# A change to a kernel

A Trainium2 kernel in raw Bass. Each change is traced through the code before it is run; then its result is given, and at the end why.

## The inputs

From the reference program:

~~~python
D_MODEL = 1024
BATCH = 1
SEQ = 1024
DEPTH = 2
N_EVEN = (DEPTH + 1) // 2
N_ODD = DEPTH // 2
LRU_WIDTH = 512
LRU_BLOCKS = 8
LRU_BLOCK = LRU_WIDTH // LRU_BLOCKS
LRU_CONV = 4
LRU_C = 8.0
MLA_HEADS = 8
Q_LORA = 256
KV_LORA = 128
QK_NOPE = 64
QK_ROPE = 32
V_HEAD = 64
ROPE_THETA = 10000.0
Q_BLOCK = 128
EVEN_IN = 2 * LRU_WIDTH + Q_LORA + KV_LORA + QK_ROPE
EVEN_MIX = LRU_WIDTH + MLA_HEADS * V_HEAD
M_HEADS = 4
M_QK = 128
M_V = 256
M_CHUNK = 64
GATE_CAP = 15.0
ODD_IN = 2 * M_HEADS * M_QK + 2 * M_HEADS * M_V + 2 * M_HEADS
ODD_MIX = M_HEADS * M_V
D_FF = 2816
FFN_CONV = 3
EPS = 1e-6
kernel_name = "hybrid_rglru_mla_mlstm_convffn"
~~~

The reference program's inputs, by name, type and shape:

~~~text
x: float32 [1, 1024, 1024]
positions: int32 [1, 1024]
e_norm_g: float32 [1, 1024]
e_w_in: float32 [1, 1024, 1440]
e_lru_conv_w: float32 [1, 4, 512]
e_lru_conv_b: float32 [1, 512]
e_lru_w_a: float32 [1, 8, 64, 64]
e_lru_b_a: float32 [1, 8, 64]
e_lru_w_x: float32 [1, 8, 64, 64]
e_lru_b_x: float32 [1, 8, 64]
e_lru_lambda: float32 [1, 512]
e_q_norm_g: float32 [1, 256]
e_w_qb: float32 [1, 256, 768]
e_kv_norm_g: float32 [1, 128]
e_w_kvb: float32 [1, 128, 1024]
e_w_out: float32 [1, 1024, 1024]
o_norm_g: float32 [1, 1024]
o_w_in: float32 [1, 1024, 3080]
o_b_igate: float32 [1, 4]
o_b_fgate: float32 [1, 4]
o_out_norm_g: float32 [1, 1024]
o_w_out: float32 [1, 1024, 1024]
f_norm_g: float32 [2, 1024]
f_w_up: float32 [2, 1024, 5632]
f_conv_w: float32 [2, 3, 5632]
f_conv_b: float32 [2, 5632]
f_w_down: float32 [2, 2816, 1024]
final_norm_g: float32 [1024]
~~~

## The kernel

This version passes the check below. Parts that the changes do not touch are left out, as marked.

~~~python
from contextlib import ExitStack
import numpy as np
import concourse.bass as bass
from concourse import mybir
ALU = mybir.AluOpType
ACT = mybir.ActivationFunctionType
F32 = mybir.dt.float32
F32R = mybir.dt.float32r
I32 = mybir.dt.int32
AX_X = mybir.AxisListType.X
P = 128
D = 1024
S = 1024
HALF = 512
KT = D // P
TT = S // P
EPS = 1e-6
LRU_W = 512
LRU_T = LRU_W // P
Q_LORA = 256
KV_LORA = 128
HEADS = 8
NOPE, ROPE, VH = 64, 32, 64
# ... lines 24 to 29 left out
FT = D_FF // P
FG = FT // 2
RING = 4
STAGE = 2
T_L0_OUT = 2 * LRU_T + 4
# ... lines 35 to 40 left out
TILES = T_FFN1 + 3 * FT
# ... lines 42 to 49 left out
C_ID, C_ONE, C_TRI, C_MASKQ, C_MASKS, C_ROPE = 0, P, 2 * P, 3 * P, 4 * P, 5 * P
NCON = 5 * P + 8
TWO_PI = 2.0 * np.pi
RED1 = 6.28125
RED2 = float(np.float32(np.floor((TWO_PI - RED1) * 2 ** 18) / 2 ** 18))
RED3 = float(TWO_PI - RED1 - RED2)
MAGIC = 12582912.0
SIN_MAX = 3.1415925
BIG = 1e30
class Chain:
    def __init__(self, eng, sem):
        self.eng, self.sem, self.n, self.shift = eng, sem, 0, 0
    def link(self, ins):
        ins.then_inc(self.sem, 1)
        self.n += 1
        self.eng.wait_ge(self.sem, self.shift + self.n)
    def add(self, ins):
        ins.then_inc(self.sem, 1)
        self.n += 1
        return self.n
    def wait(self, n):
        self.eng.wait_ge(self.sem, self.shift + n)
    def enter(self, i, per):
        self.shift, self.start, self.per = i * per, self.n, per
    def leave(self, count):
        assert self.n - self.start == self.per, (self.n - self.start, self.per)
        self.n += self.per * (count - 1)
        self.shift = 0
def build(nc, wt, xt, pos, par, con, wqb, wkvb, wlru, wg, spill, out):
    with ExitStack() as ctx:
# ... lines 80 to 82 left out
        def sem(name):
            if name not in sems:
                sems[name] = ctx.enter_context(nc.semaphore(name))
            return sems[name]
# ... lines 87 to 89 left out
        KB = 1024
# ... lines 91 to 97 left out
        ahi = at("ahi", 40 * KB, [P, KT, S], F32R)
        alo = at("alo", 72 * KB, [P, KT, S], F32R)
        c0 = 104 * KB
        cons = at("cons", c0, [P, NCON])
# ... lines 102 to 120 left out
        ylru = at("ylru", sh + 16 * KB, [P, LRU_T, S])
# ... lines 122 to 126 left out
        vtok = at("vtok", sh, [P, TT, HEADS * VH])
# ... lines 128 to 132 left out
        lat = at("lat", x0, [P, 3, S])
        posi = at("posi", x0, [P, S], I32)
        kpe = at("kpe", x0 + 12 * KB, [P, S])
        tab = at("tab", x0 + 16 * KB, [P, S])
        wqb_s = at("wqb_s", x0 + 20 * KB, [P, 2, 1024])
        wlru_s = at("wlru_s", x0 + 20 * KB, [P, LRU_T, 2 * P])
        wlfix = at("wlfix", x0 + 24 * KB, [P, 2, 2 * P])
        wkvb_s = at("wkvb_s", x0 + 28 * KB, [P, 1024])
        wh = at("wh", x0 + 32 * KB, [P, 2, 3 * P])
# ... lines 142 to 201 left out
        ps = psum("ps", [P, 8, HALF])
        halves = [slice(s * HALF, (s + 1) * HALF) for s in range(2)]
        w_landed = [sem(f"w_landed{n}") for n in range(STAGE)]
        w_hi, w_ready, w_used = sem("w_hi"), sem("w_ready"), sem("w_used")
# ... lines 206 to 210 left out
        def _(sp):
            sp.dma_start(pars[:], par).then_inc(sem("pars_in"), 16)
            def load(t, n, round_):
                if n is not None:
                    sp.wait_ge(w_ready, n)
                sp.dma_start(stage[:, round_, :], wt[bass.ds(t * P, P), :]).then_inc(w_landed[round_], 16)
# ... lines 217 to 223 left out
            sp.dma_start(posi[64:128, :], pos[64:128, :]).then_inc(sem("pos_in"), 16)
            with sp.Fori(1, TILES // STAGE) as i:
                for r in range(STAGE):
                    load(i * STAGE + r, (i - 1) * STAGE + r + 1, r)
# ... lines 228 to 234 left out
        def _(pool):
            def split(r, landed, hi_count, used):
                slot, st = r % RING, r % STAGE
                pool.wait_ge(w_landed[st], landed)
                if used is not None:
                    pool.wait_ge(w_used, used)
                nc.gpsimd.tensor_tensor(whi[:, slot, :], stage[:, st, :], one_col.to_broadcast([P, 1024]),
                                        ALU.mult).then_inc(w_hi, 1)
                rest(r, hi_count)
            def rest(r, hi_count):
                slot, st = r % RING, r % STAGE
                pool.wait_ge(w_hi, hi_count)
                nc.gpsimd.tensor_tensor(wlo[:, slot, :], stage[:, st, :], whi[:, slot, :].bitcast(F32),
# ... lines 248 to 277 stand in the diff
        norms = ["n0", "nk", "nq", "F0n", "n1", "F1n", "nf"]
        small_norms = {"nk": 1, "nq": 2}
        norm_banks = {"n0": (6, 7), "nk": (2, 3), "nq": (4, 5), "F0n": (6, 7), "n1": (1, 4), "F1n": (6, 7),
                      "nf": (1, 4)}
# ... lines 282 to 296 left out
        def pe_sums(pe, name, s, squares):
            bank = norm_banks[name][s]
            def add(src, first, last):
# ... lines 300 to 303 left out
            if name in small_norms:
                for k in range(small_norms[name]):
                    pe.wait_ge(sem("norm_sq"), sq_count(name, k, s))
                    mm = add(squares[:, k, :], k == 0, k == small_norms[name] - 1)
            else:
                pe.wait_ge(sem("norm_acc"), acc_count(name, KT - 2, s))
                add(acc, True, False)
                pe.wait_ge(sem("norm_sq"), sq_count(name, KT - 1, s))
                mm = add(squares[:, (KT - 1) % 2, :], False, True)
# ... lines 313 to 342 left out
        def dve_accumulate(dve, name, k, s):
# ... lines 344 to 346 left out
            nc.vector.tensor_tensor(acc[:, halves[s]], (sq[:, 0, :] if k == 1 else acc)[:, halves[s]],
                                    sq[:, k % 2, halves[s]], ALU.add).then_inc(sem("norm_acc"), 1)
# ... lines 349 to 355 left out
        def dve_norm(dve, ch, name, gain):
            work = [(n % KT, halves[n // KT]) for n in range(2 * KT)]
            def lo(n):
                k, tok = work[n]
                dve.wait_ge(sem("norm_hi"), nbase(name, "piece") + n + 1)
                nc.vector.tensor_tensor(alo[:, k, tok], xnf[:, n % 2, 0:HALF], ahi[:, k, tok].bitcast(F32),
                                        ALU.subtract).then_inc(sem("norm_ready"), 1)
# ... lines 363 to 382 left out
        def m_tile(pe, t, slot, banks, evac=None, xn=None):
            pe.wait_ge(w_ready, t + 1)
            for s in range(2):
# ... lines 386 to 393 left out
                mm.then_inc(half_done if s == 0 else w_used, 1)
        def normed_tiles(pe, t, name, count=2):
            pe.wait_ge(w_ready, t + count)
            for s in range(2):
                for k in range(KT):
# ... lines 399 to 401 left out
                    for n in range(count):
                        mm = product3(ps[:, 2 * n + s, :], slice(k * P, (k + 1) * P), (t + n) % RING,
                                      (ahi[:, k, :], alo[:, k, :]), k == 0, k == KT - 1, halves[s])
                        if k == KT - 1:
                            mm.then_inc(half_done if s == 0 else w_used, 1)
        def pe_mlp(pe, L, t0, next_norm):
# ... lines 408 to 411 left out
            def down(t, slots, g, last):
                pe.wait_ge(w_ready, t + 2)
                if not last:
                    pe.wait_ge(sem(L + "hid"), g * 2 + 2)
                for n in range(2 * KT):
# ... lines 417 to 420 left out
                    for j in range(2):
                        mm = product3(ps[:, 4 + n % 4, :], slice(m * P, (m + 1) * P), slots[j],
                                      (hid_hi[:, j, :], hid_lo[:, j, :]), j == 0, j == 1, halves[s])
                        if n == 2 * KT - 1:
                            mm.then_inc(w_used, 1)
# ... lines 426 to 452 left out
        def act_mlp(act, ch, L, t0):
            hb = half_base(t0)
            def evac(n, t, gv, first=False):
# ... lines 456 to 458 left out
                for s in range(2):
                    if s == 0:
                        act.wait_ge(half_done, n * 2 + (hb + gv + 1))
                    else:
                        act.wait_ge(w_used, t + gv + 1)
                    nc.scalar.copy(buf[:, 2 + s * HALF:2 + (s + 1) * HALF],
                                   ps[:, 2 * gv + s, :]).then_inc(sem(L + "up_read"), 1)
            def finish(n, j, down=None):
# ... lines 467 to 469 left out
                if down is not None:
                    act.wait_ge(w_used, down)
                nc.scalar.copy(hid_hi[:, j, :], cvv[:, :]).then_inc(sem(L + "hid_hi"), 1)
# ... lines 473 to 496 left out
        def dve_mlp(dve, ch, L, t0, layer, next_norm):
            col = _cols[f"conv{layer}"]
            def conv_step(n, gv, i):
# ... lines 500 to 508 left out
                else:
                    nc.vector.scalar_tensor_tensor(out=dst[:, :], in0=src[:, 2:S + 2], scalar=w(2), in1=dst[:, :],
                                                   op0=ALU.mult, op1=ALU.add).then_inc(sem(L + "conv"), 1)
# ... lines 512 to 517 left out
            def lo(n, j):
                dve.wait_ge(sem(L + "hid_hi"), n + 1)
                nc.vector.tensor_tensor(hid_lo[:, j, :], cvv[:, :], hid_hi[:, j, :].bitcast(F32),
                                        ALU.subtract).then_inc(sem(L + "hid"), 1)
                dve.wait_ge(sem(L + "hid"), n + 1)
            def last_half(n, s):
# ... lines 524 to 533 left out
                nc.vector.tensor_tensor(hid_lo[:, 1, tok], dst, hid_hi[:, 1, tok].bitcast(F32),
                                        ALU.subtract).then_inc(sem(L + "hid"), 1)
            def add(g, t_last, last, between):
                for n in range(2 * KT):
# ... lines 538 to 540 left out
                    else:
                        dve.wait_ge(w_used, t_last + 1)
                    h = hT[:, m, s * HALF:(s + 1) * HALF]
                    nc.vector.tensor_tensor(h, h, ps[:, 4 + n % 4, :], ALU.add).then_inc(sem(L + "added"), 1)
# ... lines 545 to 590 left out
        def dve_mixed_out(dve, ch, t0, x_count, next_norm):
            hb = half_base(t0)
            for m, s in out_order:
# ... lines 594 to 596 left out
                else:
                    dve.wait_ge(w_used, t0 + m + 1)
                h = hT[:, m, halves[s]]
                nc.vector.tensor_tensor(h, h, ps[:, out_bank(m) + s, :], ALU.add).then_inc(sem("L1res"), 1)
# ... lines 601 to 606 left out
        def dve_out(dve, ch, L, t0, x_count, next_norm):
            hb = half_base(t0)
            for m in range(KT):
                dve.wait_ge(x_in[m], x_count)
                for s in range(2):
                    if s == 0:
                        dve.wait_ge(half_done, hb + m + 1)
                    else:
                        dve.wait_ge(w_used, t0 + m + 1)
                    h = hT[:, m, s * HALF:(s + 1) * HALF]
                    nc.vector.tensor_tensor(h, h, ps[:, 2 * (m % 2) + s, :], ALU.add).then_inc(sem(L + "res"), 1)
# ... lines 618 to 621 left out
        def _(pe):
            pe.sem_inc(sem("yt"), 1)
            pe.sem_inc(sem("o"), 2)
            def raw_tiles():
                lag = 8
                for n in range(2 * KT + lag):
                    if n < 2 * KT:
                        s, k = n // KT, n % KT
                        if n == 0:
                            pe.wait_ge(w_ready, 2)
                        pe.wait_ge(sem("norm_ready"), n + 1)
                        for j in range(2):
                            mm = product3(ps[:, 2 * j + s, :], slice(k * P, (k + 1) * P), j,
                                          (ahi[:, k, :], alo[:, k, :]), k == 0, k == KT - 1, halves[s])
                            if k == KT - 1:
                                mm.then_inc(half_done if s == 0 else w_used, 1)
# ... lines 638 to 645 left out
                    if n >= lag:
                        if n == lag:
                            pe.wait_ge(w_ready, 3)
# ... lines 649 to 651 left out
                        if k == KT - 1:
                            mm.then_inc(half_done if s == 0 else w_used, 1)
# ... lines 654 to 667 left out
            pe.wait_ge(sem("const_in"), 16)
            raw_tiles()
            m_tile(pe, 3, 3 % RING, (0, 1), lambda s: pe.wait_ge(sem("xr_out"), s + 1))
            lru_gates(0)
            for j in range(2, LRU_T):
# ... lines 673 to 675 left out
                m_tile(pe, 2 * j + 1, (2 * j + 1) % RING, (0, 1), lambda s: pe.wait_ge(sem("gt_out"), j))
            t = 2 * LRU_T
            m_tile(pe, t, t % RING, (2, 3), lambda s: pe.wait_ge(sem("xr_out"), 2 * LRU_T + s - 1))
            lru_gates(LRU_T - 1)
            m_tile(pe, t + 1, (t + 1) % RING, (0, 1), lambda s: pe.wait_ge(sem("gt_out"), LRU_T))
            for s in range(2):
                pe_sums(pe, "nk", s, sqb)
            pe.wait_ge(sem("lru_r"), LRU_T)
# ... lines 684 to 686 left out
            pe.wait_ge(sem("lru_i"), LRU_T)
            def latent_sums(s):
                if s == 1:
                    pe.wait_ge(sem("lat_in"), 3)
# ... lines 691 to 695 left out
            pe.wait_ge(sem("wb_in"), 32)
            pe.wait_ge(sem("kv_normed"), 1)
            wv = wkvb_s[:, :].rearrange("p (h e) -> p h e", h=HEADS)[:, :, NOPE:NOPE + VH]
            for c in range(TT):
                if c >= 2:
                    pe.wait_ge(sem("v_read"), c - 1)
                nc.tensor.matmul(ps[:, 0 + c % 2, :], lat[:, 2, c * P:(c + 1) * P], wv,
                                 start=True, stop=True).then_inc(sem("v_mm"), 1)
            def project(h, par, part, bank=0):
                if part == 0:
                    pe.wait_ge(sem("wh_in"), h * 3 + 3)
                if bank == 0 and not (isinstance(h, int) and h == 0):
                    pe.wait_ge(sem("proj_read"), h * 4 + part)
# ... lines 709 to 717 left out
                mm.then_inc(sem("proj"), 1)
# ... lines 719 to 778 left out
            pe.wait_ge(sem("v_read"), TT)
# ... lines 780 to 788 left out
            pe.wait_ge(sem("lru_split"), LRU_T)
            pe.wait_ge(sem("y_read"), len(turns) * (HEADS // 2) + 1)
            m_tiles(pe, T_L0_OUT, KT, sem("L0res"), None)
# ... lines 792 to 844 left out
            with pe.Fori(0, 2) as n:
                for j in range(4):
                    slot = (T_L1_V + j) % RING
                    pe.wait_ge(w_ready, n * 4 + (T_L1_V + j + 1))
                    for c in range(TT):
                        if j == 0:
                            pe.wait_ge(sem("l1_read"), n * 8 + (4 * MH + c + 1 - TT))
# ... lines 852 to 861 left out
                        if c == TT - 1:
                            mm.then_inc(w_used, 1)
                        elif j == 3:
                            mm.then_inc(sem("v1_mm"), 1)
            pe.wait_ge(sem("l1_read"), 4 * MH + 2 * TT)
# ... lines 867 to 885 left out
            def out_gate(c, part):
                m, s = c, part // 4
                t = T_L1_O + m
                if part == 0:
                    pe.wait_ge(w_ready, t + 1)
                if part % 4 == 0 and 2 * m + s >= 1:
                    pe.wait_ge(sem("o_raw"), 2 * m + s)
                for k in (2 * (part % 4), 2 * (part % 4) + 1):
                    mm = product3(ps[:, 4, :], slice(k * P, (k + 1) * P), t % RING,
                                  (ahi[:, k, :], alo[:, k, :]), k == 0, k == KT - 1, halves[s])
                if part % 4 == 3:
                    mm.then_inc(half_done if s == 0 else w_used, 1)
            def chunk_head(c, h, between):
                tok = slice(c * P, (c + 1) * P)
# ... lines 900 to 906 left out
                for part in between:
                    out_gate(c, part)
# ... lines 909 to 930 left out
            for c in range(TT):
                if c + 1 < TT:
                    chunk_scores(c + 1)
                for h in range(MH):
# ... lines 935 to 946 stand in the diff
            for n, (m, s) in enumerate(out_order):
                t = T_L1_OUT + m
                if s == 0:
                    pe.wait_ge(w_ready, t + 1)
# ... lines 951 to 955 left out
                for k in range(KT):
                    if n in (0, 3):
                        pe.wait_ge(sem("L1mix"), s * KT + k + 1)
                    mm = product3(ps[:, bank, :], slice(k * P, (k + 1) * P), t % RING,
                                  (ahi[:, k, :], alo[:, k, :]), k == 0, k == KT - 1, halves[s])
                mm.then_inc(half_done if s == 0 else w_used, 1)
                if n == 0:
                    chunk_turn(TT - 1, range(2))
# ... lines 964 to 969 left out
        def _(act):
            ch = Chain(act, sem("act_chain"))
            act.sem_inc(sem("probs"), 1)
            act.sem_inc(sem("pt_read"), 2)
            act.dma_start(cons[:], con).then_inc(sem("const_in"), 16)
            act.dma_start(wlru_s[:], wlru).then_inc(sem("wlru_in"), 16)
            act.dma_start(wkvb_s[:], wkvb).then_inc(sem("wb_in"), 16)
# ... lines 977 to 979 left out
            def first_hi(r):
                act.wait_ge(w_landed[r % STAGE], 16 * (r // STAGE + 1))
                nc.scalar.copy(whi[:, r, :], stage[:, r % STAGE, :]).then_inc(w_hi, 1)
            def raw_hi(k, s):
                act.wait_ge((x_in, x_second)[s][k], 16)
                nc.scalar.mul(ahi[:, k, halves[s]], hT[:, k, halves[s]], pcol("e_g", k)).then_inc(sem("norm_hi"), 1)
            def spread_read(s):
                act.wait_ge(sem("norm_bc"), nbase("n0", "half") + s + 1)
                nc.scalar.copy(rbc[:, halves[s]], ps[:, norm_banks["n0"][s], :]).then_inc(sem("rbc_in"), 1)
# ... lines 989 to 1004 left out
            def gate_weights(j):
                if j >= 2:
                    act.wait_ge(sem("lru_pre"), 4 * (j - 1))
                nc.scalar.copy(wlfix[:, j % 2, :], wlru_s[:, j, :]).then_inc(sem("wlfix_in"), 1)
# ... lines 1009 to 1012 left out
            for j in range(LRU_T):
# ... lines 1014 to 1019 left out
                if j >= 1:
                    act.wait_ge(sem("ylru"), j)
# ... lines 1022 to 1029 left out
                if j + 2 < LRU_T:
                    gate_weights(j + 2)
                if j == 1:
                    act.wait_ge(sem("angles"), 1)
                    nc.scalar.activation(tab[64:128, :], lat[64:128, 1, :], ACT.Sin,
                                         scale=cons[64:128, C_ROPE + 3:C_ROPE + 4]).then_inc(sem("tab_ready"), 1)
            t = 2 * LRU_T
            act.dma_start(wqb_s[:], wqb).then_inc(sem("wb_in"), 16)
            act.wait_ge(sem("lat_in"), 1)
            for s in range(2):
                act_square(act, "nk", 0, s, lat[:, 2, :], sqb)
            for s in range(2):
                act_std(act, "nk", s)
            for k in range(2):
                act.wait_ge(sem("lat_in"), k + 2)
                for s in range(2):
# ... lines 1046 to 1051 stand in the diff
                nc.scalar.copy(ahi[:, j, :], ylru[:, j, :]).then_inc(sem("lru_hi"), 1)
# ... lines 1053 to 1066 stand in the diff
                act.wait_ge(sem("proj"), h * 4 + (part + 1))
                if part < 2:
                    nc.scalar.mul(qh[0:NOPE, par, tok], ps[0:NOPE, bank, :], QK_SCALE).then_inc(sem("q_nope"), 1)
                else:
                    nc.scalar.copy(kh[0:NOPE, par, tok], ps[0:NOPE, bank, :]).then_inc(sem("proj_read"), 1)
# ... lines 1072 to 1078 left out
            def turned(k, step, grp):
                act.wait_ge(sem("o"), step + 1)
                for n, (a, w) in enumerate(groups_of(order[k])):
                    act.wait_ge(sem("pt"), grp + (n + 1))
                    nc.scalar.copy(ptb[:, k % 2, a * P:(a + w) * P],
                                   ps[:, 5 + (group_parity[k] + n) % 2, 0:w * P]).then_inc(sem("pt_read"), 1)
            def y_hi(p, n):
                _, first, blocks = turns[n]
                act.wait_ge(sem("yt"), (p * 3 + (n + 1)) + 1)
                hi = ahi[:, bass.ds(p + LRU_T, 1), first * P:(first + blocks) * P]
                nc.scalar.copy(hi.rearrange("p a b -> p (a b)"),
                               ps[:, 0, 0:blocks * P]).then_inc(sem("y_hi"), 1)
            def head_pair(p, last=False):
                for i in range(16):
# ... lines 1093 to 1098 left out
                            y_hi(p, n)
                    if k < 4 and not (last and par == 1):
                        nope(p * 2 + par + 1, 1 - par, k)
                    if k == 4 and not last:
# ... lines 1103 to 1110 stand in the diff
            with act.Fori(0, HEADS // 2 - 1) as p:
                head_pair(p)
            head_pair(HEADS // 2 - 1, last=True)
            act.wait_ge(sem("o"), 8 * HEADS + 2)
            for k in range(KT):
                act.dma_start(hT[:, k, :], xt[k * P:(k + 1) * P, :]).then_inc(x_in[k], 16)
            act_squares(act, "F0n", lambda k, s: act.wait_ge(sem("L0res"), 2 * k + s + 5))
# ... lines 1118 to 1125 left out
            nc.scalar.copy(wghi[:], wgs[:]).then_inc(sem("wg_hi"), 1)
            hb = half_base(T_L1)
            def head_part(h, qk):
                for s in range(2):
                    if s == 0:
                        act.wait_ge(half_done, hb + 2 * h + qk + 1)
                    else:
                        act.wait_ge(w_used, T_L1 + 2 * h + qk + 1)
# ... lines 1134 to 1136 left out
                    else:
                        ins = nc.scalar.copy(kT[:, h, tok], ps[:, 2 + s, :])
# ... lines 1139 to 1142 left out
            nc.scalar.copy(grow, spread_banks(4)[0:8, :]).then_inc(sem("g_in"), 1)
            head_part(1, 0)
            tv = gt.rearrange("p (c g) -> p c g", c=TT)
# ... lines 1146 to 1148 left out
            ch.link(nc.scalar.activation(gex.rearrange("p (c g) -> p c g", c=TT), tv[:, :, MH:2 * MH], ACT.Exp,
# ... lines 1150 to 1158 left out
            with act.Fori(0, 2) as n:
                for c in range(TT):
                    if c < TT - 1:
                        act.wait_ge(sem("v1_mm"), n * (TT - 1) + (c + 1))
                    else:
                        act.wait_ge(w_used, n * 4 + (T_L1_V + 4))
# ... lines 1165 to 1184 left out
            def gate_done(m, s):
                if s == 0:
                    act.wait_ge(half_done, hb + m + 1)
                else:
                    act.wait_ge(w_used, T_L1_O + m + 1)
            def gate_raw(m, s):
                gate_done(m, s)
                nc.scalar.copy(gate_place(m, s), gate_bank(4)).then_inc(sem("o_raw"), 1)
# ... lines 1193 to 1195 left out
            def mix_hi(m, s):
                act.wait_ge(sem("y_gated"), s * KT + m + 1)
                nc.scalar.copy(ahi[:, m, halves[s]].rearrange("p (c t) -> p c t", c=4),
                               vaug[:, 4 * s:4 * s + 4, m // 2, (m % 2) * P:(m % 2 + 1) * P]
                               ).then_inc(sem("L1hi"), 1)
# ... lines 1201 to 1203 left out
            for c in range(TT):
                for h in range(MH):
                    n = 4 * c + h
                    if h == 2:
                        gate_raw(c, 0)
# ... lines 1209 to 1212 left out
                                  g_exp[:, n:n + 1]).then_inc(sem("m_inter_read"), 1)
                    if h >= 1:
                        squares(c, h - 1)
                    if c == TT - 1:
# ... lines 1217 to 1229 stand in the diff
                mix_hi(m, 1)
            act.wait_ge(sem("L1mix"), 2 * KT)
            for k in range(KT):
                act.dma_start(hT[:, k, :], spill[:, k * S:(k + 1) * S]).then_inc(x_in[k], 16)
# ... lines 1234 to 1239 left out
        def _(dve):
            ch = Chain(dve, sem("dve_chain"))
# ... lines 1242 to 1248 left out
            lam = pars[:, _cols["lru"]:_cols["lru"] + 8 * LRU_T].rearrange("p (j n) -> p j n", n=8)[:, :, 7]
# ... lines 1250 to 1252 left out
            ch.link(nc.vector.tensor_scalar(l2, l1, 2.0, None, ALU.add))
# ... lines 1254 to 1256 left out
            ch.link(nc.vector.tensor_scalar(l3, l2, 1.0 / 17, 1.0 / 15, ALU.mult, ALU.add))
            for n in (13, 11, 9, 7, 5, 3, 1):
                ch.link(nc.vector.tensor_tensor(l3, l3, l2, ALU.mult))
                ch.link(nc.vector.tensor_scalar(l3, l3, 1.0 / n, None, ALU.add))
# ... lines 1261 to 1263 left out
            ch.link(nc.vector.scalar_tensor_tensor(out=lcoef, in0=l0, scalar=4.0, in1=l3, op0=ALU.mult,
                                                   op1=ALU.add))
            nc.vector.tensor_scalar(lexp, lcoef, -2.0, None, ALU.mult).then_inc(sem("lcoef"), 1)
            def raw_lo(k, s):
                dve.wait_ge(sem("norm_hi"), s * KT + k + 1)
                nc.vector.scalar_tensor_tensor(out=alo[:, k, halves[s]], in0=hT[:, k, halves[s]],
                                               scalar=pcol("e_g", k), in1=ahi[:, k, halves[s]].bitcast(F32),
                                               op0=ALU.mult, op1=ALU.subtract).then_inc(sem("norm_ready"), 1)
            for s in range(2):
                for k in range(KT):
# ... lines 1274 to 1276 left out
                    if s == 1 and k == 5:
                        dve.wait_ge(sem("const_in"), 16)
# ... lines 1279 to 1282 left out
            def branch_in(j):
# ... lines 1284 to 1286 left out
                for s in range(2):
                    if s == 0:
                        dve.wait_ge(half_done, 2 * j + 1)
                    else:
                        dve.wait_ge(w_used, 2 * j + 1)
# ... lines 1292 to 1294 left out
            def branch_conv(j):
# ... lines 1296 to 1300 left out
                ch.link(nc.vector.tensor_scalar(xc[:, :], xrp[:, 0:S], lru_col(j, 0), lru_col(j, 4),
                                                ALU.mult, ALU.add))
                for n in (1, 2):
                    ch.link(nc.vector.scalar_tensor_tensor(out=xc[:, :], in0=xrp[:, n:n + S], scalar=lru_col(j, n),
                                                           in1=xc[:, :], op0=ALU.mult, op1=ALU.add))
                nc.vector.scalar_tensor_tensor(out=xc[:, :], in0=xrp[:, 3:3 + S], scalar=lru_col(j, 3), in1=xc[:, :],
                                               op0=ALU.mult, op1=ALU.add).then_inc(sem("xc_ready"), 1)
# ... lines 1308 to 1311 left out
            def branch_scan(j):
                dve.wait_ge(sem("lru_sq"), j + 1)
                ch.link(nc.vector.scalar_tensor_tensor(out=ls[:, :], in0=lc[:, :], scalar=1.0, in1=ls[:, :],
                                                       op0=ALU.add, op1=ALU.mult))
                ch.link(nc.vector.tensor_tensor(ls[:, :], ls[:, :], li[:, :], ALU.mult))
                ch.link(nc.vector.tensor_tensor_scan(ylru[:, j, :], lc[:, :], ls[:, :], 0.0, ALU.mult, ALU.add))
                dve.wait_ge(sem("gelu"), j + 1)
                nc.vector.tensor_tensor(ylru[:, j, :], ylru[:, j, :], lg[:, :], ALU.mult).then_inc(sem("ylru"), 1)
            def gate_in(j):
                if j >= 1:
# ... lines 1322 to 1328 stand in the diff
            for j in range(1, LRU_T):
                if j >= 2:
                    branch_in(j)
                branch_input(j - 1)
# ... lines 1333 to 1335 left out
            def latent(n, t, bank):
                dve.wait_ge(w_used, t + 1)
                nc.vector.tensor_tensor(lat[:, n, :], spread_banks(bank), rbc[:, :], ALU.mult
                                        ).then_inc(sem("lat_in"), 1)
            t = 2 * LRU_T
            dve.wait_ge(sem("tab_ready"), 1)
            latent(2, t, 2)
            branch_input(LRU_T - 1)
            branch_scan(LRU_T - 1)
# ... lines 1345 to 1347 left out
            dve.wait_ge(sem("ylru"), LRU_T)
            tabr = lg[64:128, :]
            ch.link(nc.vector.tensor_tensor(tabr, tab[64:128, :], rbc[64:128, :], ALU.mult))
            dve.wait_ge(sem("lat_in"), 1)
            dve.wait_ge(sem("norm_bc"), nbase("nk", "half") + 2)
            nc.vector.scalar_tensor_tensor(out=lat[:, 2, :], in0=lat[:, 2, :], scalar=pcol("kv_g", 0),
                                           in1=spread_banks(2), op0=ALU.mult, op1=ALU.mult
                                           ).then_inc(sem("kv_normed"), 1)
            latent(1, t + 2, 4)
            for s in range(2):
                dve_diagonal(dve, ch, "nq", s, diagb)
            dve.wait_ge(sem("norm_bc"), nbase("nq", "half") + 2)
            for k in range(2):
# ... lines 1361 to 1376 stand in the diff
                nc.vector.tensor_copy(kh[a32, par, :], kpe[a32, :]).then_inc(sem("kpe_in"), 1)
            def rotate(h, par, part, bank=0):
                tok = slice(part * HALF, (part + 1) * HALF)
                dve.wait_ge(sem("q_nope"), h * 2 + (part + 1))
                nc.vector.scalar_tensor_tensor(out=rt1[a32, tok], in0=ps[a32, bank, :], scalar=QK_SCALE,
# ... lines 1382 to 1384 left out
                nc.vector.tensor_tensor(qh[a32, par, tok], rt1[a32, tok], rt2[a32, tok], ALU.add
                                        ).then_inc(sem("proj_read"), 1)
            def maxima(k, step):
# ... lines 1388 to 1391 left out
                if not isinstance(step, int) or step >= 1:
                    dve.wait_ge(sem("probs"), step)
                ch.link(nc.vector.tensor_tensor(sc[:, n - P:n], sc[:, n - P:n], maskq, ALU.add))
# ... lines 1395 to 1405 left out
            def y_lo(p, n):
                _, first, blocks = turns[n]
                tok = slice(first * P, (first + blocks) * P)
                dve.wait_ge(sem("y_hi"), p * 3 + (n + 1))
                hi = ahi[:, bass.ds(p + LRU_T, 1), tok].rearrange("p a b -> p (a b)")
                lo = alo[:, bass.ds(p + LRU_T, 1), tok].rearrange("p a b -> p (a b)")
                nc.vector.tensor_tensor(lo, ps[:, 0, 0:blocks * P], hi.bitcast(F32), ALU.subtract
# ... lines 1413 to 1422 left out
                        if par == 1 and k == min(slot + 1, 7):
                            y_lo(p, n)
            for part in range(2):
                rotate(0, 0, part, first_banks[part])
            for i in range(2):
                maxima(i, i)
            with dve.Fori(0, HEADS // 2 - 1) as p:
                ch.enter(p, 36)
                head_pair(p)
            ch.leave(HEADS // 2 - 1)
            head_pair(HEADS // 2 - 1, last=True)
            dve_out(dve, ch, "L0", T_L0_OUT, 32, "F0n")
# ... lines 1435 to 1439 left out
            nc.vector.tensor_tensor(wglo[:], wgs[:], wghi[:].bitcast(F32), ALU.subtract).then_inc(sem("wg_split"), 1)
            dve.wait_ge(sem("g_pre"), 1)
            nc.vector.tensor_tensor(gz, ps[:, 6, 0:8 * TT], pcol("gate_b", 0, 8 * TT), ALU.add
                                    ).then_inc(sem("g_z"), 1)
            dve.wait_ge(sem("g_cum"), 1)
            tv = gt.rearrange("p (c g) -> p c g", c=TT)
            nc.vector.scalar_tensor_tensor(out=ga.rearrange("p (c g) -> p c g", c=TT), in0=tv[:, :, 0:MH],
                                           scalar=GATE_CAP, in1=ps[:, 5, 0:32].rearrange("p (c g) -> p c g", c=TT),
                                           op0=ALU.mult, op1=ALU.add).then_inc(sem("g_a"), 1)
# ... lines 1449 to 1457 left out
            for h in range(MH):
                ch.add(nc.vector.tensor_tensor_scan(m_next[:, h::MH], g_row[:, h:32:MH], g_row[:, 32 + h:64:MH], 0.0,
                                                    ALU.max, ALU.subtract))
# ... lines 1461 to 1468 left out
            nc.vector.tensor_tensor(g_exp[:, 0:32], gz[:, 0:32], m_tok, ALU.subtract)
            nc.vector.tensor_tensor(g_exp[:, 32:64], gnb, m_tok, ALU.subtract)
# ... lines 1471 to 1508 left out
            def gate(m, s):
                dve.wait_ge(sem("sigo"), s * KT + m + 1)
                nc.vector.tensor_tensor(gated(m, s), gated(m, s), (kT if s == 0 else qT)[:, :, m * P:(m + 1) * P],
                                        ALU.mult).then_inc(sem("y_gated"), 1)
            def mix_lo(m, s):
                dve.wait_ge(sem("L1hi"), s * KT + m + 1)
                nc.vector.tensor_tensor(alo[:, m, halves[s]].rearrange("p (c t) -> p c t", c=4), gated(m, s),
                                        ahi[:, m, halves[s]].bitcast(F32).rearrange("p (c t) -> p c t", c=4),
                                        ALU.subtract).then_inc(sem("L1mix"), 1)
# ... lines 1518 to 1522 left out
            for c in range(TT):
                if c >= 1:
                    dve.wait_ge(sem("m_hn"), c)
                for h in range(MH):
# ... lines 1527 to 1529 left out
                    nc.vector.tensor_tensor(mnum[:, h, 0:MV + 1], ps[:, 3, 0:MV + 1], mtmp[:, 0:MV + 1],
                                            ALU.add).then_inc(sem("m_num_read"), 1)
                    dve.wait_ge(sem("m_kv"), n + 1)
                    nc.vector.scalar_tensor_tensor(out=cst[:, h, 0:MV + 1], in0=cst[:, h, 0:MV + 1],
                                                   scalar=g_exp[:, 96 + n:97 + n], in1=ps[:, 6, 0:MV + 1],
# ... lines 1535 to 1541 stand in the diff
                    stab_rows(c + 2)
                if c >= 1:
                    gather(c - 1, (1,))
                dve.wait_ge(sem("m_num_read"), 4 * c + 4)
                ch.link(nc.vector.scalar_tensor_tensor(out=mden, in0=mnum[:, :, MV], scalar=-1.0,
                                                       in1=mnum[:, :, MV], op0=ALU.mult, op1=ALU.max))
                ch.link(nc.vector.tensor_tensor(mden, mden, g_exp[:, 32 + 4 * c:36 + 4 * c], ALU.max))
                ch.link(nc.vector.reciprocal(mrd, mden))
                ch.link(nc.vector.tensor_tensor(mt2, mrd, mrd, ALU.mult))
                dve.wait_ge(sem("m_sq"), 4 * c + 4)
# ... lines 1552 to 1557 stand in the diff
                if c >= 1:
                    dve.wait_ge(sem("m_turned"), 2 * c)
# ... lines 1560 to 1566 stand in the diff
            for m in range(KT):
                gate(m, 1)
                if m >= 2:
                    mix_lo(m - 2, 1)
            for m in range(KT - 2, KT):
                mix_lo(m, 1)
# ... lines 1573 to 1587 left out
def _mlp_tiles(up, down):
    def ups(f):
        return [_m_tile(up, slice(f * P, (f + 1) * P)), _m_tile(up, slice(D_FF + f * P, D_FF + (f + 1) * P))]
# ... lines 1591 to 1597 left out
def kernel(**inputs):
# ... lines 1599 to 1603 left out
    for j in range(LRU_T):
        tiles += [_m_tile(w0, slice(j * P, (j + 1) * P)), _m_tile(w0, slice(LRU_W + j * P, LRU_W + (j + 1) * P))]
# ... lines 1606 to 1643 left out
    par = np.zeros((P, NPAR), np.float32)
# ... lines 1645 to 1658 left out
    for l in range(2):
        rows = [a["f_conv_w"][l, n] for n in range(3)] + [a["f_conv_b"][l]]
# ... lines 1661 to 1670 left out
    con[NOPE:, C_ROPE] = np.tile(freq, 4)
# ... lines 1672 to 1687 left out
~~~

## The check

Each version is built for the chip and then run in the instruction-level simulator with its race detector on. The run must end, and the outputs must be finite and agree with the reference within bounds. A version can fail by a data race, a semaphore race, a deadlock, NaN or inf, wrong values, a read of memory that it has not written, or a refusal by the build. The simulator fills memory that was never written with NaN and refuses most reads of bytes that still belong to an earlier tile. The race detector takes semaphore waits and drains, with what follows from them, as order. Queue order serves between TensorE's matmuls and transposes, except in the row-tile case below; on another engine it does not order a compute instruction's write after an earlier compute instruction's read, whatever the distance. It also counts as data races, when nothing orders them, two engines on one PSUM bank and 32-partition quadrant, reads included; two matmuls from different row tiles of one tiling mode into one bank and quadrant; and two Pool instructions in which different Q7 cores both read or both write the same 16 partitions, the cores being counted from each operand's start partition. A wait on an engine's compute instruction covers its earlier compute instructions. Most reads of SBUF or PSUM bytes last written under another tensor's name are refused, padding included.

## Change 1, to the kernel above

~~~diff
--- before.py
+++ after.py
@@ -248,30 +248,7 @@
                                         ALU.subtract).then_inc(w_ready, 1)
             for r in range(RING):
                 rest(r, r + 1)
-            ch = Chain(pool, sem("pool_chain"))
-            rows = slice(64, 128)
-            pool.wait_ge(w_ready, RING)
-            pool.wait_ge(sem("const_in"), 16)
-            pool.wait_ge(sem("pos_in"), 16)
-            posf, ang, turns_part = lat[rows, 2, :], lat[rows, 1, :], lat[rows, 0, :]
-            def rc(n):
-                return cons[rows, C_ROPE + n:C_ROPE + n + 1]
-            def subtract_turns(part):
-                ch.link(nc.gpsimd.tensor_scalar(turns_part, posf, -part, None, ALU.mult))
-                ch.link(nc.gpsimd.tensor_tensor(ang, ang, turns_part, ALU.add))
-            ch.link(nc.gpsimd.tensor_copy(posf, posi[rows, :]))
-            ch.link(nc.gpsimd.tensor_scalar(ang, posf, rc(0), None, ALU.mult))
-            ch.link(nc.gpsimd.tensor_scalar(posf, ang, 1.0 / TWO_PI, rc(1), ALU.mult, ALU.add))
-            ch.link(nc.gpsimd.tensor_scalar(posf, posf, MAGIC, MAGIC, ALU.add, ALU.subtract))
-            for r in range(RING):
-                split(r, (RING // STAGE + r // STAGE + 1) * 16, RING + r + 1, r + 1)
-            pool.wait_ge(w_ready, 2 * RING)
-            for part in (RED1, RED2, RED3):
-                subtract_turns(part)
-            ch.link(nc.gpsimd.tensor_scalar(ang, ang, rc(2), SIN_MAX, ALU.add, ALU.min))
-            nc.gpsimd.tensor_scalar(ang, ang, -SIN_MAX, None, ALU.max).then_inc(sem("angles"), 1)
-            pool.wait_ge(sem("angles"), 1)
-            with pool.Fori(2, TILES // RING) as i:
+            with pool.Fori(1, TILES // RING) as i:
                 for r in range(RING):
                     split(r, (i * (RING // STAGE) + r // STAGE + 1) * 16, i * RING + r + 1,
                           (i - 1) * RING + r + 1)
@@ -935,12 +912,14 @@
                     if c < TT - 1:
                         inside, behind_head = (((0,), (1,)), ((2,), (3,)), ((), (4, 5)), ((6,), (7,)))[h]
                     else:
-                        inside, behind_head = (((0, 1), (2,)), ((3,), (4,)), ((5,), (6,)), ((7,), ()))[h]
+                        inside, behind_head = (((0,), (1,)), ((2,), (3,)), ((4,), ()), ((5,), ()))[h]
                     chunk_head(c, h, inside)
                     for part in behind_head:
                         out_gate(c, part)
                     if c >= 1 and h % 2:
                         chunk_turn(c - 1, (h // 2,))
+            for part in (6, 7):
+                out_gate(TT - 1, part)
             for name, n in (("mw", 4 * TT), ("msw", TT), ("mkw", 4 * TT), ("m_num_read", 4 * TT),
                             ("m_inter_read", 4 * TT)):
                 pe.wait_ge(sem(name), n)
@@ -1046,6 +1025,18 @@
                     act_square(act, "nq", k, s, lat[:, k, :], sqb)
             for s in range(2):
                 act_std(act, "nq", s)
+            act.wait_ge(sem("wb_in"), 32)
+            act.wait_ge(sem("kv_normed"), 1)
+            act.wait_ge(sem("lat_in"), 3)
+            def head_weights(h, par):
+                if not isinstance(h, int) or h >= 2:
+                    act.wait_ge(sem("proj"), h * 4 - 4)
+                for n in range(2):
+                    nc.scalar.copy(wh[:, par, n * P:(n + 1) * P],
+                                   wqb_s[:, n, bass.ds(h * P, P)]).then_inc(sem("wh_in"), 1)
+                nc.scalar.copy(wh[:, par, 2 * P:3 * P], wkvb_s[:, bass.ds(h * P, P)]).then_inc(sem("wh_in"), 1)
+            head_weights(0, 0)
+            head_weights(1, 1)
             act.wait_ge(w_used, T_L0_OUT)
             for j in range(LRU_T):
                 act.wait_ge(sem("ylru"), j + 1)
@@ -1053,14 +1044,6 @@
             for c in range(TT):
                 act.wait_ge(sem("v_mm"), c + 1)
                 nc.scalar.copy(vtok[:, c, :], ps[:, 0 + c % 2, :]).then_inc(sem("v_read"), 1)
-            act.wait_ge(sem("wb_in"), 32)
-            def head_weights(h, par):
-                if not isinstance(h, int) or h >= 2:
-                    act.wait_ge(sem("proj"), h * 4 - 4)
-                for n in range(2):
-                    nc.scalar.copy(wh[:, par, n * P:(n + 1) * P],
-                                   wqb_s[:, n, bass.ds(h * P, P)]).then_inc(sem("wh_in"), 1)
-                nc.scalar.copy(wh[:, par, 2 * P:3 * P], wkvb_s[:, bass.ds(h * P, P)]).then_inc(sem("wh_in"), 1)
             def nope(h, par, part, bank=0):
                 s = part % 2
                 tok = halves[s]
@@ -1103,8 +1086,6 @@
                         head_weights(p * 2 + par + 2, par)
             act.wait_ge(sem("kpe_in"), 2)
             act.wait_ge(sem("ylru"), LRU_T)
-            head_weights(0, 0)
-            head_weights(1, 1)
             for part in range(4):
                 nope(0, 0, part, first_banks[part])
             exps(0, 0)
@@ -1217,13 +1198,18 @@
                         for m in (2 * h, 2 * h + 1):
                             gate_sigmoid(m, 0)
                 squares(c, MH - 1)
-                gate_raw(c, 1)
+                if c < TT - 1:
+                    gate_raw(c, 1)
+                else:
+                    for m in range(6):
+                        mix_hi(m, 0)
                 if c + 2 < TT:
                     stab(c + 2)
                 act.wait_ge(sem("m_v"), c + 1)
                 nc.scalar.activation(msd, mt2, ACT.Sqrt, bias=eps, scale=1.0 / MV).then_inc(sem("m_sd"), 1)
-            for m in range(KT):
+            for m in range(6, KT):
                 mix_hi(m, 0)
+            gate_raw(TT - 1, 1)
             for m in range(KT):
                 gate_sigmoid(m, 1)
             for m in range(KT):
@@ -1322,7 +1308,23 @@
                     dve.wait_ge(sem("ylru"), j)
                 dve.wait_ge(w_used, 2 * j + 2)
                 nc.vector.tensor_tensor(lg[:, :], spread_banks(2 if j == 0 else 0), rbc[:, :], ALU.mult).then_inc(sem("gt_out"), 1)
+            def angles():
+                dve.wait_ge(sem("pos_in"), 16)
+                rows = slice(64, 128)
+                posf, ang = lat[rows, 2, :], lat[rows, 1, :]
+                def rc(n):
+                    return cons[rows, C_ROPE + n:C_ROPE + n + 1]
+                ch.link(nc.vector.tensor_copy(posf, posi[rows, :]))
+                ch.link(nc.vector.tensor_scalar(ang, posf, rc(0), None, ALU.mult))
+                ch.link(nc.vector.tensor_scalar(posf, ang, 1.0 / TWO_PI, rc(1), ALU.mult, ALU.add))
+                ch.link(nc.vector.tensor_scalar(posf, posf, MAGIC, MAGIC, ALU.add, ALU.subtract))
+                for part in (RED1, RED2, RED3):
+                    ch.link(nc.vector.scalar_tensor_tensor(out=ang, in0=posf, scalar=-part, in1=ang, op0=ALU.mult,
+                                                           op1=ALU.add))
+                ch.link(nc.vector.tensor_scalar(ang, ang, rc(2), SIN_MAX, ALU.add, ALU.min))
+                nc.vector.tensor_scalar(ang, ang, -SIN_MAX, None, ALU.max).then_inc(sem("angles"), 1)
             branch_in(0)
+            angles()
             branch_conv(0)
             branch_in(1)
             gate_in(0)
@@ -1361,16 +1363,16 @@
                 nc.vector.scalar_tensor_tensor(out=lat[:, k, :], in0=lat[:, k, :], scalar=pcol("q_g", k),
                                                in1=spread_banks(4), op0=ALU.mult, op1=ALU.mult
                                                ).then_inc(sem("q_normed"), 1)
+            for j in range(LRU_T):
+                dve.wait_ge(sem("lru_hi"), j + 1)
+                nc.vector.tensor_tensor(alo[:, j, :], ylru[:, j, :], ahi[:, j, :].bitcast(F32),
+                                        ALU.subtract).then_inc(sem("lru_split"), 1)
             dve.wait_ge(w_used, T_L0_OUT)
             a32, b32 = slice(NOPE, QK), slice(QK, P)
             kr = spread_banks(6)
             nc.vector.tensor_tensor(rt1[a32, :], kr[a32, :], lg[a32, :], ALU.mult)
             ch.link(nc.vector.tensor_tensor(rt2[a32, :], kr[b32, :], lg[b32, :], ALU.mult))
             nc.vector.tensor_tensor(kpe[a32, :], rt1[a32, :], rt2[a32, :], ALU.add).then_inc(sem("kpe_ready"), 1)
-            for j in range(LRU_T):
-                dve.wait_ge(sem("lru_hi"), j + 1)
-                nc.vector.tensor_tensor(alo[:, j, :], ylru[:, j, :], ahi[:, j, :].bitcast(F32),
-                                        ALU.subtract).then_inc(sem("lru_split"), 1)
             dve.wait_ge(sem("kpe_ready"), 1)
             dve.wait_ge(sem("lru_split"), LRU_T)
             for par in range(2):
@@ -1535,7 +1537,7 @@
                                                    op0=ALU.mult, op1=ALU.add).then_inc(sem("m_state"), 1)
                     if c >= 1 and h == 2:
                         gather(c - 1, (0,))
-                    if c == TT - 1:
+                    if c == TT - 1 and h < 3:
                         for m in (2 * h, 2 * h + 1):
                             gate(m, 0)
                 if 1 <= c < TT - 2:
@@ -1552,6 +1554,11 @@
                 nc.vector.tensor_tensor(mt2, mt2, mss, ALU.mult).then_inc(sem("m_v"), 1)
                 if c + 2 < TT:
                     weights(c + 2)
+                if c == TT - 1:
+                    for m in (6, 7):
+                        gate(m, 0)
+                    for m in range(4):
+                        mix_lo(m, 0)
                 dve.wait_ge(sem("m_sd"), c + 1)
                 ch.link(nc.vector.reciprocal(mrs, msd))
                 ch.link(nc.vector.tensor_tensor(msc, mrs, mrd, ALU.mult))
@@ -1560,7 +1567,7 @@
                 for h in range(MH):
                     ins = nc.vector.tensor_scalar(mhn[:, h, :], mnum[:, h, 0:MV], msc[:, h:h + 1], None, ALU.mult)
                 ins.then_inc(sem("m_hn"), 1)
-            for m in range(KT):
+            for m in range(4, KT):
                 mix_lo(m, 0)
             gather(TT - 1, range(2))
             dve.wait_ge(sem("m_y"), 8 * TT)
~~~

### Trace

1. The diff, hunk by hunk.
- Pool: the angle block and the unrolled second round of `split` go; the loop becomes `Fori(1, TILES // RING)`. It touches `lat`, `posi`, `cons`, `w_landed`, `w_used`, `w_hi`, `w_ready`, `angles`.
- PE, chunk 7: gate parts are redistributed, and parts 6 and 7 are issued after the chunk loop (bank 4, `half_done`, `w_used`).
- ACT: `head_weights` and its first two calls move up, ahead of the wait on `w_used >= T_L0_OUT` (`wh`, `wqb_s`, `wkvb_s`, `wh_in`).
- ACT, chunk 7: `gate_raw(7, 1)` moves behind the half-0 mixes, and `mix_hi(0..5, 0)` moves before the square root.
- DVE: new `angles()` after `branch_in(0)`.
- DVE: the `lru_split` loop moves before the kpe rotation.
- DVE, chunk 7: gates 6 and 7 and `mix_lo(0..3, 0)` move between `m_v` and `m_sd`.

2. Pool counts. The removed round used landed `(2 + r//2 + 1) * 16`, hi count `4 + r + 1`, used `r + 1`. The new trip i=1 gives `(1*2 + r//2 + 1)*16`, so 48, 48, 64, 64; hi counts 5..8; used 1..4. These are identical. Trip i=2 gives landed 80, hi count 9, used 5, as before. SP still waits for `w_ready` before it reloads a stage slot. The Pool chain semaphore has no remaining printed user. The counts agree.

3. Could removing the Pool waits expose something? `w_ready >= RING` and `>= 2*RING` ordered Pool's own instructions. In the new loop each `rest` waits for its `w_hi`, each overwrite of slot r waits for `w_used`, and the landing wait itself needs SP to have seen `w_ready`. The first trip overwrites slot 0 only after `w_used >= 1`. This closes.

4. `angles()` on DVE: are its inputs ordered? `dve.wait_ge(sem("pos_in"), 16)` covers `posi`. `cons` is covered by the earlier `dve.wait_ge(sem("const_in"), 16)` at s=1, k=5. It writes `lat` planes 1 and 2, at x0+4 KB to x0+12 KB; `posi` is x0 to x0+4 KB, so the copy does not overlap its source. The old turns plane over `posi` is no longer written. Pool waited for `pos_in` as well, beside its two other waits, on weight splits and on constants. SP's lines before that DMA are left out.

5. Same-engine hazards and legality. The Trainium skill (VectorE page) says the drain does not make a same-engine read after write safe. Each step except the last goes through `ch.link`, which waits, so posf and ang are settled before each use. The last writes ang and increments `angles`, and ACT waits for `angles` before its Sin. All operands start at partition 64, so the two SBUF inputs of `scalar_tensor_tensor` share a quadrant. Immediate plus `[P,1]` fp32 scalars are legal. The arithmetic `posf * -part + ang` repeats the two old Pool operations, and adding and subtracting MAGIC in fp32 still rounds to an integer. `Chain.enter` records the current n and `Chain.leave` asserts only the difference, 36 for the head loop, so nine more links leave it valid.

6. Who overwrites ang later? `latent(2, t, 2)` follows `dve.wait_ge(sem("tab_ready"), 1)`, incremented by the ACT Sin that reads plane 1. The later `latent(1, ...)` is behind it too. Can ACT and DVE wait on each other? ACT waits for `angles` at j=1, while DVE issues `angles()` before `branch_conv(0)`; beyond its own chain it waits only for the position DMA, and `branch_in(0)` before it needs of ACT only earlier work. This closes as far as the printed lines go.

7. Early `head_weights`. It reads `wqb_s` and `wkvb_s` after `wb_in >= 32`, which is exactly the two DMAs. `h` is 0 then 1, so no `proj` wait applies. It writes `wh`, x0+32 KB to x0+35 KB. `wqb_s` ends at x0+28 KB and `wkvb_s` at x0+32 KB, so those do not overlap. Does another buffer share those bytes? Lines 142 to 201 are left out. The waits given are `kv_normed`, which follows `ylru >= LRU_T`, the nk norm and the `rbc` read for `tabr`, and `lat_in >= 3`, which follows the last `rbc` read in `latent(1)`. Buffers still live after that (`sqb`, `diagb`, `lg`) have unseen addresses, so this stays a risk without a printed fault. PE reads only after `wh_in >= 3`. For a cycle: the preceding nq squares already waited for `lat_in` 3, and `kv_normed` precedes that on DVE. None appears.

8. `lru_split` earlier. DVE waits for `lru_hi`, which ACT issues after `w_used >= T_L0_OUT` and `ylru`; neither needs the kpe rotation. Writing `alo[:, j, :]` after `lru_hi` therefore implies that PE finished the normed tiles. Input `ylru` is not altered. `kpe_ready` merely comes later, still before `kpe_in`, for which ACT waits. Banks 6 and 7 stay occupied longer; PE's guard on their next use is in left-out lines. Someone waiting on `lru_split` as a proxy for the kpe reads would be hurt, but the printed PE wait on it comes after all heads, which need `kpe_in`. Closed there.

9. PE, chunk 7. Parts run h0: 0, 1; h1: 2, 3; h2: 4; h3: 5; then 6, 7. Each part appears once, in order. Part 0 needs `o_raw` 14, given by `gate_raw(6, 1)`. Part 4, inside h2, needs `o_raw` 15. ACT issues `gate_raw(7, 0)` at the start of h==2, needing `half_done` of part 3, which PE issued behind h1. ACT reaches h2 after squares(7, 0), which needs only DVE's head-0 numerator. DVE's gates there need `sigo` from ACT's h0. No cycle.

10. Bank 4's s=1 group now stays open across `chunk_turn(6, (1,))`. Its bank is in left-out lines. Previously part 4, behind h1, opened the group before `chunk_turn(6, (0,))`, so interleaving with turn 0 is established, with turn 1 not. It is noted as a smaller uncertainty. Beyond what the waits in `chunk_head` already imply, the loop's closing waits need only numerator and inter reads, already reachable.

11. ACT/DVE end of chunk 7. DVE issues gates 0..5 in h0..h2, so `y_gated` reaches 6. ACT runs squares(7, 3), then `mix_hi(0..5, 0)` needing 1..6. DVE gets `m_sq` 32, increments `m_v`, then issues gates 6 and 7 needing `sigo` 7 and 8, which ACT gave in h3. Next, `mix_lo(0..3, 0)` needs `L1hi` 1..4. ACT then takes `m_v` 8 and gives `m_sd` 8. DVE proceeds. ACT's mixes 6 and 7 need `y_gated` 7 and 8, already issued. No cycle.

12. Is `ahi` overwritten while PE reads it? `mix_hi(m, 0)` writes `halves[0]`. Parts 4..7 read with `halves[1]`; parts 0..3 read half 0 and ended with the `half_done` awaited in `gate_raw(7, 0)`. The race does not occur, and `alo` follows through `L1hi`. The values for s=0 are vaug chunks 0..3, gathered long before chunk 7. `mix_lo` reads gated data after `L1hi`, which implies `y_gated`.

13. `gate_raw(7, 1)` now waits for `w_used` of part 7, which PE issues without a fresh `o_raw` wait. It still precedes `gate_sigmoid(7, 1)`, and `o_raw` ends at 16. `mix_lo(4..7, 0)` follows `m_hn` and completes `L1mix` 8; PE's first output needs that, then turns chunk 7; DVE's gather waits for that turn afterwards. The order holds.

14. Weighing. No printed line gives a certain fault. The riskiest new access is ACT's write of half 0 of `ahi` while PE still computes gate parts 6 and 7; it is closed by `act.wait_ge(half_done, hb + m + 1)` and by `halves[s]`. The remaining doubts are the unseen neighbours of `wh` and the unseen turn bank. The forecast is that the version passes.

Verdict before the run: it passes the check (chance of passing: 79 in 100).

### Result

The version passed the check.

## Why change 1 passed

A near version read memory that it had not written, or went out of bounds:

~~~text
RuntimeError: Attempt to read data for sbuf tensor ylru_69 (id: 27) accessed memory that's potentially conflicting with
  - qh_76 (line 94, 
~~~

From that version to this one:

~~~diff
--- before.py
+++ after.py
@@ -1039,4 +1039,7 @@
             head_weights(1, 1)
             act.wait_ge(w_used, T_L0_OUT)
+            for j in range(LRU_T):
+                act.wait_ge(sem("ylru"), j + 1)
+                nc.scalar.copy(ahi[:, j, :], ylru[:, j, :]).then_inc(sem("lru_hi"), 1)
             for c in range(TT):
                 act.wait_ge(sem("v_mm"), c + 1)
@@ -1087,7 +1090,4 @@
                 nope(0, 0, part, first_banks[part])
             exps(0, 0)
-            for j in range(LRU_T):
-                act.wait_ge(sem("ylru"), j + 1)
-                nc.scalar.copy(ahi[:, j, :], ylru[:, j, :]).then_inc(sem("lru_hi"), 1)
             with act.Fori(0, HEADS // 2 - 1) as p:
                 head_pair(p)
@@ -1364,4 +1364,8 @@
                                                in1=spread_banks(4), op0=ALU.mult, op1=ALU.mult
                                                ).then_inc(sem("q_normed"), 1)
+            for j in range(LRU_T):
+                dve.wait_ge(sem("lru_hi"), j + 1)
+                nc.vector.tensor_tensor(alo[:, j, :], ylru[:, j, :], ahi[:, j, :].bitcast(F32),
+                                        ALU.subtract).then_inc(sem("lru_split"), 1)
             dve.wait_ge(w_used, T_L0_OUT)
             a32, b32 = slice(NOPE, QK), slice(QK, P)
@@ -1371,4 +1375,5 @@
             nc.vector.tensor_tensor(kpe[a32, :], rt1[a32, :], rt2[a32, :], ALU.add).then_inc(sem("kpe_ready"), 1)
             dve.wait_ge(sem("kpe_ready"), 1)
+            dve.wait_ge(sem("lru_split"), LRU_T)
             for par in range(2):
                 nc.vector.tensor_copy(kh[a32, par, :], kpe[a32, :]).then_inc(sem("kpe_in"), 1)
@@ -1424,8 +1429,4 @@
             for i in range(2):
                 maxima(i, i)
-            for j in range(LRU_T):
-                dve.wait_ge(sem("lru_hi"), j + 1)
-                nc.vector.tensor_tensor(alo[:, j, :], ylru[:, j, :], ahi[:, j, :].bitcast(F32),
-                                        ALU.subtract).then_inc(sem("lru_split"), 1)
             with dve.Fori(0, HEADS // 2 - 1) as p:
                 ch.enter(p, 36)
~~~

The tight place is the reuse of `ylru`'s bytes by `qh`. `ylru` is declared at `sh + 16 * KB`; `qh`'s declaration is left out, but the near version's message names a `ylru` read that conflicts with `qh`.

There, ACT copied `ylru` into `ahi` after `nope(0, 0, part, first_banks[part])` and `exps(0, 0)`. DVE subtracted after `rotate(0, 0, ...)` and `maxima`. Both `nope` and `rotate` write `qh`. The message names no engine; the ACT copy is the likely first reader, since DVE's waits on `lru_hi`.

In this version the ACT copies stand before the `vtok` copies, and DVE's split loop stands before the kpe rotation. DVE then passes `dve.wait_ge(sem("lru_split"), LRU_T)` before it increments `kpe_in`, and ACT passes `act.wait_ge(sem("kpe_in"), 2)` before its first `nope`. Each split follows its `lru_hi`, so all four reads on each engine end before `qh` is written. `rotate` also waits for `q_nope`, which `nope` increments. Change 1 moves the split loop earlier and keeps both waits.

The deciding rule comes from the stated check and the message: most reads of SBUF or PSUM bytes last written under another tensor's name are refused. The new angle block holds through `ch.link` and the `tab_ready` wait.

The trace in hindsight. The forecast was right, but step 8, where the tight place lies, closed on another ground. It tested `lru_split` as a proxy for kpe reads and never asked when `qh` takes over `ylru`'s bytes; the `kpe_in` chain it mentions is what protects them.

Step 5 is false in "nine more links". The copy, three scalar operations, three `scalar_tensor_tensor` and one final linked `tensor_scalar` make eight; the last operation increments `angles`. The conclusion about `ch.enter` stands.

Steps 4, 7 and 10 rested partly on left-out lines: SP's lines before the position DMA, the neighbours of `wh`, and the bank of `chunk_turn`. The pass settles those three doubts for the check, not for the chip. Steps 11 to 13 recount correctly.

To carry over. When a change moves the last reads of a tensor whose bytes another name takes over, follow the semaphore chain from each reader to the first write under the new name, including indirect waits such as `lru_split` to `kpe_in`.
